# A change to a kernel

A Trainium2 kernel in raw Bass. Each change is traced through the code before it is run; then its result is given, and at the end why.

## The inputs

From the reference program:

~~~python
D_MODEL = 1024
BATCH = 1
SEQ = 512
DEPTH = 1
CHUNK = 64
Q_BLOCK = 128
HEAD_DIM = 64
N_HEADS_SPARSE = 8
N_HEADS_SB = 8
W_SPARSE = N_HEADS_SPARSE * HEAD_DIM
W_SB = N_HEADS_SB * HEAD_DIM
N_IDX_HEADS = 8
IDX_DIM = 64
INDEX_TOPK = 256
N_BUCKETS = 32
MAX_DISTANCE = 128
D_FF = -(-8 * D_MODEL // (3 * 256)) * 256
RMS_EPS = 1e-6
IN_SIZES = (W_SPARSE, W_SPARSE, W_SPARSE,
            N_IDX_HEADS * IDX_DIM, IDX_DIM, N_IDX_HEADS,
            W_SB, W_SB, W_SB,
            D_MODEL, D_MODEL)
IN_WIDTH = sum(IN_SIZES)
kernel_name = 'hybrid_dsa_stickbreaking_block'
_drawn_inputs = setup_inputs
def setup_inputs(seed: int = 0) -> dict:
    key = jax.random.key(seed)
    ks = jax.random.split(key, 16)
    f32 = jnp.float32
    def w(k, shape, fan_in):
        return jax.random.normal(k, shape, f32) * fan_in ** -0.5
    def gain(k):
        return 1.0 + 0.05 * jax.random.normal(k, (DEPTH, D_MODEL), f32)
    return {
        'x': jax.random.normal(ks[0], (BATCH, SEQ, D_MODEL), f32),
        'w_in': w(ks[1], (DEPTH, D_MODEL, IN_WIDTH), D_MODEL),
        'w_branch_sparse': w(ks[2], (DEPTH, W_SPARSE, D_MODEL), W_SPARSE),
        'w_branch_sb': w(ks[3], (DEPTH, W_SB, D_MODEL), W_SB),
        'w_out': w(ks[4], (DEPTH, D_MODEL, D_MODEL), D_MODEL),
        'w_gate_up': w(ks[5], (DEPTH, D_MODEL, 2 * D_FF), D_MODEL),
        'w_down': w(ks[6], (DEPTH, D_FF, D_MODEL), D_FF),
        'g_pre_mix': gain(ks[7]),
        'g_post_mix': gain(ks[8]),
        'g_pre_ffn': gain(ks[9]),
        'g_post_ffn': gain(ks[10]),
        'rel_bias': 0.5 * jax.random.normal(ks[11], (N_BUCKETS, N_HEADS_SPARSE), f32),
    }
def setup_inputs(seed=0):
    import zlib
    import numpy as np
    out = dict(_drawn_inputs(seed))
    spreads = {}
    factors = {}
    for name, (base, spread) in spreads.items():
        noise = np.random.default_rng([zlib.crc32(name.encode()), seed]).standard_normal(out[name].shape)
        drawn = base * np.exp(spread * noise) if base else spread * noise
        out[name] = __import__('jax').numpy.asarray(drawn.astype(out[name].dtype))
    for name, factor in factors.items():
        out[name] = (out[name] * factor).astype(out[name].dtype)
    return out
~~~

## The kernel

This version passes the check below. Parts that the changes do not touch are left out, as marked.

~~~python
import math
from contextlib import ExitStack
import numpy as np
import concourse.bass as bass
from concourse import mybir
F32 = mybir.dt.float32
F32R = mybir.dt.float32r
ACT = mybir.ActivationFunctionType
ALU = mybir.AluOpType
P = 128
D, S = 1024, 512
KC = D // P
TB = S // P
HD = 64
HEADS = 8
# ... lines 16 to 18 left out
FF = -(-8 * D // (3 * 256)) * 256
FC = FF // P
EPS = 1e-6
BUCKETS, MAX_DISTANCE = 32, 128
W = HEADS * HD
# ... lines 24 to 29 left out
KW = HD + HEADS
WARM = 14
RING = 4
T_QKB = 0
T_V = T_QKB + 2
# ... lines 35 to 41 left out
T_DOWN = T_UP + 2 * FC
T_END = T_DOWN + FC
PACK = {4: 0, 3: 512, 1: 896, 2: 1024}
TRI = 1280
ALL = 2 * HEADS
FILL = T_BR - T_FILL
GATES = T_GA - T_FILL
READ = PAIRS + 2
LAST = 4
REPLACED = -3.4e38
OUTSIDE = -3.0e38
MASKED = -1.0e30
FIRST_FILL = 16
STEPS = (5, 8, 1)
ROUNDS = TOPK // 8
FIRST_ROUNDS = 11
def fill_range(i, part):
    first = FIRST_FILL + i * sum(STEPS) + sum(STEPS[:part])
# ... lines 60 to 62 left out
def t5_bucket(rel):
    half = BUCKETS // 2
# ... lines 65 to 70 left out
def bias_runs():
    runs = []
    for e in range(383):
        b = t5_bucket(e - 255)
        if runs and runs[-1][0] == b:
            runs[-1][2] = e + 1
        else:
            runs.append([b, e, e + 1])
    runs[-1][2] = 384
    return runs
def build(nc, first, gain_cols, first_kw, x, w_in, w_branch_sparse, w_branch_sb, w_out, w_gate_up, w_down,
          g_pre_mix, g_post_mix, g_pre_ffn, g_post_ffn, rel_bias, out):
    ctx = ExitStack()
    def sem(name):
        return ctx.enter_context(nc.semaphore(name))
    top = [0]
    def sb(name, cols, dt=F32, rows=P):
        shape = [rows] + (list(cols) if isinstance(cols, (list, tuple)) else [cols])
        t = nc.alloc_sbuf_tensor_at(name, shape, dt, offset=base + top[0])
        top[0] += -(-int(np.prod(shape[1:])) * 4 // 32) * 32
        return t
    base = -(-nc.sbuf_base // 512) * 512
    h_hi, h_lo = sb("h_hi", [KC, S], F32R), sb("h_lo", [KC, S], F32R)
    raw = sb("raw", [4, 1024])
# ... lines 95 to 104 stand in the diff
    rel_t = sb("rel_t", BUCKETS, rows=HEADS)
    rel_far = sb("rel_far", 1, rows=HEADS)
    g_cols = sb("g_cols", KC)
    top[0] = zone1 = -(-top[0] // 512) * 512
    proj = sb("proj", [16, S])
    v_tok = sb("v_tok", [TB, 1024])
    heads_out = top[0]
    o_hi, o_lo = sb("o_hi", [KC, S], F32R), sb("o_lo", [KC, S], F32R)
    score = sb("score", TRI)
    zone2 = top[0]
    e_buf = sb("e_buf", [2, TRI])
# ... lines 116 to 123 left out
    end = top[0]
    top[0] = zone2
    x_in = sb("x_in", [TB, D])
    qi_twice, qi_lo = sb("qi_twice", [HEADS, S], F32R), sb("qi_lo", [HEADS, S], F32R)
    ki_at = top[0]
    ki_both, ki_hi = sb("ki_both", S, F32R), sb("ki_hi", S, F32R)
    kw_raw = sb("kw_raw", [KC, KW])
# ... lines 131 to 136 stand in the diff
    top[0] = w_hi_at + 4 * D
    one_row = sb("one_row", P, rows=1)
    top[0] = w_hi_at + 4 * 3 * D
    g_in = sb("g_in", D, rows=1)
    top[0] = zone2 - 4 * TRI
    kw_hi, kw_lo = sb("kw_hi", [KC, KW], F32R), sb("kw_lo", [KC, KW], F32R)
    assert top[0] <= zone2
    top[0] = zone1
    xg_hi = sb("xg_hi", [KC, S], F32R)
    after_xg = top[0]
    xf = sb("xf", [RING, 1024])
    xg_lo = sb("xg_lo", [KC, S], F32R)
    top[0] = after_xg
    wv_hi, wv_lo = sb("wv_hi", [LAST, 1024], F32R), sb("wv_lo", [LAST, 1024], F32R)
    top[0] = heads_out
# ... lines 152 to 158 stand in the diff
    ends = sb("ends", TRI)
    top[0] = zone1
    wo_hi, wo_lo = sb("wo_hi", [LAST, D], F32R), sb("wo_lo", [LAST, D], F32R)
    wu_hi, wu_lo = sb("wu_hi", [2, D], F32R), sb("wu_lo", [2, D], F32R)
    top[0] = zone1
    wd_hi, wd_lo = sb("wd_hi", [LAST, D], F32R), sb("wd_lo", [LAST, D], F32R)
    top[0] = zone1
    act = sb("act", [FC, S])
    d_hi, d_lo = sb("d_hi", [2, S], F32R), sb("d_lo", [2, S], F32R)
    silu = sb("silu", [2, S])
    y_buf = sb("y_buf", [TB, D])
    g_mix_row, g_out_row, g_ffn_row = sb("g_mix_row", D), sb("g_out_row", D), sb("g_ffn_row", D)
    assert top[0] <= zone2
    top[0] = zone2
    m_hi, m_lo = sb("m_hi", [KC, S], F32R), sb("m_lo", [KC, S], F32R)
    x1 = sb("x1", [TB, D])
    end = max(end, top[0])
    ps = ctx.enter_context(nc.psum_tensor("ps", [P, 8, 512], F32))
    flat = ps[:, :, :].rearrange("p b n -> p (b n)")
    def bank(b, cols=512):
        return ps[:, b, 0:cols]
# ... lines 180 to 184 left out
    def z(s, a, b):
        return flat[:, Z[s] + a:Z[s] + b]
    f_dram = nc.dram_tensor("f_dram", (HEADS, 384), F32, kind="Internal").ap()
    f_copies = nc.dram_tensor("f_copies", (HEADS, P, 384), F32, kind="Internal").ap()
    def sems(*names):
        return [sem(n) for n in names]
    x_in_got, x1_in = sems(*(f"x_in_got{t}" for t in range(TB))), sems(*(f"x1_in{t}" for t in range(TB)))
    small_in, kw_in, g_cols_in, g_row_in = sems("small_in", "kw_in", "g_cols_in", "g_row_in")
    first_in = sems(*(f"first_in{c}" for c in range(KC)))
    xg_hi_done, xg_lo_done, wq_hi0_done, wq_hi_done, wq_lo_done = sems(
        "xg_hi_done", "xg_lo_done", "wq_hi0_done", "wq_hi_done", "wq_lo_done")
    chunk_done, qi_rest_done = sems("chunk_done", "qi_rest_done")
# ... lines 197 to 212 stand in the diff
    qk_hi_done, q_lo_done, k_lo_done = sems("qk_hi_done", "q_lo_done", "k_lo_done")
    v_hi_done, v_lo_done, scores_done = sems("v_hi_done", "v_lo_done", "scores_done")
    out_done, o_hi_done, o_lo_done = sems("out_done", "o_hi_done", "o_lo_done")
    att_rest_done, att_out_done = sems("att_rest_done", "att_out_done")
    ends_done, keep_done, beta_done, scan_done = sems("ends_done", "keep_done", "beta_done", "scan_done")
    a_hi_done, a_lo_done = sems("a_hi_done", "a_lo_done")
    bias_mask_done, logits_done, neg_max_done, exp_done = sems("bias_mask_done", "logits_done", "neg_max_done", "exp_done")
    p_inv_done, probs_done, probs_turned = sems("p_inv_done", "probs_done", "probs_turned")
    sigmoid_done, gated, mixed, summed = sems("sigmoid_done", "gated", "mixed", "summed")
    m_hi_done, m_lo_done = sems("m_hi_done", "m_lo_done")
    silu_done, act_done, d_hi_done, d_lo_done = sems("silu_done", "act_done", "d_hi_done", "d_lo_done")
# ... lines 224 to 233 left out
    def _(sp):
# ... lines 235 to 251 left out
        def pair(d, j, src, first=None):
# ... lines 253 to 258 left out
            for u in range(2):
                dst, s = src(raw[:, at((d % 2) * 2 + u), :], j, u)
                sp.dma_start(dst, s).then_inc(raw_in, 16)
        def cols(w, first, step_j, step_u):
# ... lines 263 to 317 left out
        sp.wait_ge(m_lo_done, KC)
        sp.dma_start(g_mix_row[:, :], g_post_mix[0:1, :].partition_broadcast(P)).then_inc(g_mix_in, 16)
        sp.dma_start(x1[:, 0, :], x_rows[:, 0, :]).then_inc(x1_in[0], 16)
        sp.dma_start(g_ffn_row[:, :], g_pre_ffn[0:1, :].partition_broadcast(P)).then_inc(g_ffn_in, 16)
        sp.dma_start(x1[:, 1, :], x_rows[:, 1, :]).then_inc(x1_in[1], 16)
        pair(T_UP // 2, 0, cols(wup, 0, P, FF))
        for t in (2, 3):
            sp.dma_start(x1[:, t, :], x_rows[:, t, :]).then_inc(x1_in[t], 16)
        pair(T_UP // 2 + 1, 1, cols(wup, 0, P, FF))
        sp.dma_start(g_out_row[:, :], g_post_ffn[0:1, :].partition_broadcast(P)).then_inc(g_out_in, 16)
        with sp.Fori(2, FC) as j:
            pair(j + T_UP // 2, j, cols(wup, 0, P, FF))
        loop(T_DOWN, FC // 2, rows(w_down[0]))
        for t in range(TB - 1):
# ... lines 332 to 338 stand in the diff
    @block.tensor
    def _(pe):
        mm = nc.tensor.matmul
        def weights(t):
            pe.wait_ge(w_hi_done, t + 1)
            pe.wait_ge(w_lo_done, t + 1)
        def chunk_mms(acc, slot, c, first, last, a_hi_, a_lo_, hi=w_hi, lo=w_lo):
# ... lines 346 to 350 left out
        def proj_part(acc, slot, c0, c1, hi=w_hi, lo=w_lo):
# ... lines 352 to 354 left out
        def proj_blocks(i, t0, t1):
            hi, lo = (w_hi, w_lo) if i < 2 else (wu_hi, wu_lo)
# ... lines 357 to 360 left out
        def token_block(t, slot, act_hi_, act_lo_, first, last, hi=w_hi, lo=w_lo):
# ... lines 362 to 366 left out
        def token_tile(slot, act_hi_, act_lo_, first, last, order=range(TB), before=None, signal=None,
                       hi=w_hi, lo=w_lo):
            for i, t in enumerate(order):
                if before:
                    before(i)
                ins = token_block(t, slot, act_hi_, act_lo_, first, last, hi, lo)
# ... lines 373 to 381 stand in the diff
                if before:
                    before(t, i)
                ins = token_block(t, i, *acts[i], False, i == LAST - 1, hi, lo)
                if t == TB - 1:
                    ins.then_inc(tile_done, 1)
                elif i == LAST - 1:
# ... lines 388 to 393 stand in the diff
            ins.then_inc(block_turned, 1)
        def first_part(k, tile, u, t0, t1):
            if t0 == 0:
                weights(tile + u)
            pe.wait_ge(h_lo_done, k * TB + t1)
            ins = proj_blocks(u, t0, t1)
            if t1 == TB:
                ins.then_inc(tile_done, 1)
# ... lines 402 to 409 left out
        pe.wait_ge(const, 2)
# ... lines 411 to 444 left out
        def indexer_scores(h):
# ... lines 446 to 448 left out
            if h == 0:
                pe.wait_ge(qi_rest_done, 1)
                pe.wait_ge(ki_halves_done, 3)
# ... lines 452 to 454 left out
            for b in (3, 2, 1):
                n, rows = (b + 1) * P, slice(b * P, (b + 1) * P)
                dst = z(s, PACK[b + 1], PACK[b + 1] + n)
# ... lines 458 to 460 left out
        def heads_b_steps(first, end):
            for s in range(first, end):
                u, c = s // KC, s % KC
                if c == 0:
                    weights(T_QKB + u)
                    pe.wait_ge(qi_rest_done, u + 1)
                ins = proj_part(bank(u), u, c, c + 1)
# ... lines 468 to 474 stand in the diff
                     ident[HD:KW, HD:KW], start=True, stop=True)
        ins.then_inc(wi_done, 1)
        steps = (4, 8, 11, 14, 16)
        for j in range(PAIRS):
            heads_b_steps(steps[j], steps[j + 1])
            indexer_scores(2 * j)
            indexer_scores(2 * j + 1)
        def v_banks(i):
            if i == 0:
                pe.wait_ge(acc_free, PAIRS + 2)
            else:
                pe.wait_ge(idx_relu, min(HEADS, HEADS - 2 + i))
        for c in range(KC):
            weights(T_V + c)
            hi, lo, slot = value_slot(c)
            ins = token_tile(slot, h_hi[:, c, :], h_lo[:, c, :], c == 0, c == KC - 1,
                             order=(0, 3, 1, 2) if c == 0 else range(TB),
                             before=v_banks if c == 0 else None,
                             signal=v_done if c == KC - 1 else None, hi=hi, lo=lo)
            ins.then_inc(tile_done, 1)
        def fill(first, end):
            for s in range(first, end):
                k, c = s // KC, s % KC
                if c == 0:
# ... lines 499 to 501 left out
                    else:
                        pe.wait_ge(acc_free, READ + k - 1)
                hi, lo, slot = fill_slot(k)
                ins = proj_part(bank(k % 2), slot, c, c + 1, hi, lo)
                if c == KC - 1:
                    ins.then_inc(tile_done, 1)
        def scores(i):
# ... lines 509 to 515 left out
            elif i <= HEADS:
                pe.wait_ge(beta_done, i)
            else:
                pe.wait_ge(logits_done, i - HEADS)
            for b in (3, 2, 0, 1):
                n, a = (b + 1) * P, PACK[b + 1]
# ... lines 522 to 532 stand in the diff
            if i:
                pe.wait_ge(att_out_done, i)
            else:
                pe.wait_ge(va_kept, TB)
                pe.wait_ge(vb_kept, TB)
# ... lines 538 to 585 left out
        for c in range(KC // 2):
            pe.wait_ge(m_lo_done, c + 1)
            weights(T_OUT + c)
            token_tile(c % 2, m_hi[:, c, :], m_lo[:, c, :], c == 0, False,
                       order=(0, 2, 1, 3) if c == 0 else range(TB),
                       before=out_banks if c == 0 else None).then_inc(tile_done, 1)
# ... lines 592 to 602 left out
        def up(j):
            for u in range(2):
                for g in range(2):
# ... lines 606 to 608 left out
                    proj_part(bank(2 * u + g), g, 0, KC).then_inc(tile_done, 1)
        with pe.Fori(1, FC // 2) as j:
            up(j)
        def activations(c):
            pe.wait_ge(d_hi_done, c + 1)
            pe.wait_ge(d_lo_done, c + 1)
        def down(c, u, first, order=range(TB), before=None):
            weights(c + T_DOWN)
            activations(c)
            token_tile(u, d_hi[:, u, :], d_lo[:, u, :], first, False, order=order, before=before).then_inc(tile_done, 1)
        def down_banks(i):
            if i == 0:
                pe.wait_ge(act_done, 1 + FC)
            if i == TB - 1:
                pe.wait_ge(act_done, 2 + FC)
        down(0, 0, True, order=(0, 2, 3, 1), before=down_banks)
        down(1, 1, False)
        with pe.Fori(1, (FC - LAST) // 2) as j:
# ... lines 627 to 633 stand in the diff
        def split(d, u):
            sc.wait_ge(raw_in, d * 32 + 32)
            if not isinstance(d, int) or d >= 1:
                sc.wait_ge(tile_done, d * 2 + (u - 1))
            run(w_hi[:, at(u), :], raw[:, at((d % 2) * 2 + u), :], ACT.Copy).then_inc(w_hi_done, 1)
        def read_out(t, u, slot, scale):
            sc.wait_ge(tile_done, t + 1)
            run(proj[:, at(slot), :], ps[:, at(u), :], ACT.Copy, scale=scale).then_inc(acc_free, 1)
        def split_qk(i):
            g, h = i // 2, i % 2
            r = slice(HD * h, HD * h + HD)
            sc.wait_ge(acc_free, 2 * g + (PAIRS + 2))
            if i >= 2:
                sc.wait_ge(scores_done, i - 1)
            run(q_twice[r, h, :], proj[r, 2 * g, :], ACT.Copy).then_inc(qk_hi_done, 1)
            run(k_both[r, h, :], proj[r, 2 * g + 1, :], ACT.Copy).then_inc(qk_hi_done, 1)
            o = slice(HD - HD * h, P - HD * h)
            run(q_twice[o, h, :], proj[r, 2 * g, :], ACT.Copy).then_inc(qk_hi_done, 1)
        def split_v(g):
# ... lines 653 to 656 left out
            first = (g * P + W) % (2 * W)
            run(v_both[:, :, :, 0:HD], v_tok[:, :, first:first + P].rearrange("p t (h d) -> p h t d", h=2),
                ACT.Copy).then_inc(v_hi_done, 1)
        def square(k, t, src, dst):
            run(dst, src, ACT.Square, accum_out=sumsq[:, k * TB + t:k * TB + t + 1]).then_inc(squared[k], 1)
        def root(k, t):
            i = slice(k * TB + t, k * TB + t + 1)
            sc.wait_ge(var_done[k], t + 1)
            run(std[:, i], var[:, i], ACT.Sqrt).then_inc(root_done[k], 1)
# ... lines 666 to 694 left out
        run(kw_hi[:, :, :], kw_raw[:, :, :], ACT.Copy).then_inc(kw_hi_done, 1)
        split(T_QKB // 2, 0)
        split(T_QKB // 2, 1)
        def split_value(c):
            hi, _, slot = value_slot(c)
            sc.wait_ge(raw_in, (T_V + c) // 2 * 32 + 32)
            if c >= LAST:
                sc.wait_ge(tile_done, T_V + c - LAST + 1 - 2 if c < LAST + 2 else T_V + c - 1)
            run(hi[:, slot, :], raw[:, (T_V + c) % 4, :], ACT.Copy).then_inc(w_hi_done, 1)
        sc.wait_ge(xg_lo_done, KC)
        sc.wait_ge(wq_lo_done, KC)
        split_value(0)
        split_value(1)
# ... lines 708 to 715 stand in the diff
                run(qi_twice[r, 2 * t + h, :], ps[r, t, :], ACT.Copy).then_inc(qi_hi_done, 1)
                run(qi_twice[o, 2 * t + h, :], ps[r, t, :], ACT.Copy).then_inc(qi_hi_done, 1)
        split_value(2)
        split_value(3)
        def keep_sb(j, u, first):
            read_out(first + u, u, j * 2 + u, HD ** -0.5 if u == 0 else 1.0)
        for h in range(HEADS):
# ... lines 723 to 727 left out
            run(relu_buf[:, s, PACK[2]:TRI], z(1 - s, PACK[2], TRI), ACT.Relu, scale=HD ** -0.5).then_inc(idx_relu, 1)
# ... lines 729 to 743 left out
        def split_fill(k):
            hi, _, slot = fill_slot(k)
            sc.wait_ge(raw_in, (T_FILL + k) // 2 * 32 + 32)
            sc.wait_ge(tile_done, T_FILL + k - 2)
            run(hi[:, slot, :], raw[:, (T_FILL + k) % 4, :], ACT.Copy).then_inc(w_hi_done, 1)
        def tile_end(k):
            sc.wait_ge(tile_done, T_FILL + k + 1)
# ... lines 751 to 757 left out
            run(proj[:, slot, :], bank(k % 2), ACT.Copy,
                scale=HD ** -0.5 if k < GATES and k % 2 == 0 else 1.0).then_inc(acc_free, 1)
            if k + 3 < FILL + 2:
                split_fill(k + 3)
        def tiles(first, end):
            for k in tiles_ended(first, end):
                tile_end(k)
        def keep_and_break(i):
# ... lines 766 to 775 stand in the diff
            for b in (3, 2, 0, 1):
                e = e_buf[:, h, PACK[b + 1]:PACK[b + 1] + (b + 1) * P]
                ins = run(e, e, ACT.Exp, bias=neg_max[:, h, b:b + 1], accum_out=p_sum[:, h, b:b + 1])
            ins.then_inc(exp_done, 1)
        def turned_hi(i):
            sc.wait_ge(probs_turned, i + 1)
            run(a_hi[:, :], z(1, 0, TRI), ACT.Copy).then_inc(a_hi_done, 1)
        def att_rest_of(i):
# ... lines 784 to 786 left out
            run(att_rest[:, :], ps[HD:P, 5, :], ACT.Copy).then_inc(att_rest_done, 1)
        def out_hi(i):
            r, chunk = slice(HD * (i % 2), HD * (i % 2) + HD), (i // 2 + PAIRS) % KC
            sc.wait_ge(att_out_done, i + 1)
            run(o_hi[r, chunk, :], att_out[r, :], ACT.Copy).then_inc(o_hi_done, 1)
        def gate(slot):
            sc.wait_ge(acc_free, READ + GATES + slot + 1)
            run(proj[:, slot, :], proj[:, slot, :], ACT.Sigmoid).then_inc(sigmoid_done, 1)
# ... lines 795 to 828 left out
        split(T_OUT // 2, 1)
        split(T_OUT // 2 + 1, 0)
        split(T_OUT // 2 + 1, 1)
        for c in range(KC // 2, KC):
# ... lines 833 to 847 stand in the diff
        def first_norm(t):
            square_out(t)
            root(1, t)
        def second_norm(t):
            square_x1(t)
            root(2, t)
        first_norm(0)
        for u in range(2):
            sc.wait_ge(raw_in, T_UP // 2 * 32 + 32)
            sc.wait_ge(tile_done, T_OUT + KC // 2 - 1 + u)
            run(w_hi[:, u, :], raw[:, (T_UP + u) % 4, :], ACT.Copy).then_inc(w_hi_done, 1)
# ... lines 859 to 861 left out
        for u in range(2):
            run(wu_hi[:, u, :], raw[:, (T_UP + 2 + u) % 4, :], ACT.Copy).then_inc(w_hi_done, 1)
# ... lines 864 to 883 left out
        for u in range(2):
            sc.wait_ge(tile_done, T_UP + u + 1)
            run(w_hi[:, u, :], raw[:, (T_UP + u) % 4, :], ACT.Copy).then_inc(w_hi_done, 1)
            if u == 0:
                run(silu[:, 0, :], bank(0), ACT.Silu).then_inc(silu_done, 1)
        sc.wait_ge(tile_done, T_UP + 3)
        run(silu[:, 1, :], bank(2), ACT.Silu).then_inc(silu_done, 1)
# ... lines 891 to 899 left out
        sc.wait_ge(d_lo_done, 2 * LAST)
        for i in range(LAST):
            c = FC - LAST + i
            sc.wait_ge(raw_in, (T_DOWN + c) // 2 * 32 + 32)
# ... lines 904 to 912 stand in the diff
        nc.gpsimd.memset(one_row[:, :], 1.0).then_inc(const, 1)
        nc.gpsimd.memset(ident[:, :], 0.0).then_inc(const_gp, 1)
        gp.wait_ge(const_gp, 1)
        nc.gpsimd.affine_select(ident[:, :], ident[:, :], pattern=[[-1, P]], base=0, channel_multiplier=1,
                                compare_op=ALU.not_equal, fill=1.0).then_inc(const, 1)
        def split(d, u):
            gp.wait_ge(w_hi_done, d * 2 + (u + 1))
            nc.gpsimd.tensor_tensor(w_lo[:, at(u), :], raw[:, at((d % 2) * 2 + u), :], w_hi[:, at(u), :], sub).then_inc(w_lo_done, 1)
        def split_qk(i, tiles):
            g, h = i // 2, i % 2
            r = slice(HD * h, HD * h + HD)
            gp.wait_ge(w_lo_done, tiles)
            gp.wait_ge(q_lo_done, i + 2)
            gp.wait_ge(qk_hi_done, 3 * i + 1)
            nc.gpsimd.tensor_tensor(q_lo[r, h, :], proj[r, 2 * g, :], q_twice[r, h, :], sub).then_inc(q_lo_done, 1)
            gp.wait_ge(q_lo_done, i + 3)
        def split_v(g):
            gp.wait_ge(v_hi_done, g + 1)
            first = (g * P + W) % (2 * W)
            nc.gpsimd.tensor_tensor(v_both[:, :, :, HD:P], v_tok[:, :, first:first + P].rearrange("p t (h d) -> p h t d", h=2),
                                    v_both[:, :, :, 0:HD], sub).then_inc(v_lo_done, 1)
# ... lines 934 to 954 left out
        for c in range(KC):
            rest_wq(c)
            if c == KC - 1:
                gp.wait_ge(h_hi_done, TB)
                gp.wait_ge(wq_lo_done, KC)
                nc.gpsimd.memset(zeros8[:, :], 0.0).then_inc(const_gp, 1)
                gp.wait_ge(const_gp, 2)
            if c == 3:
                gp.wait_ge(wq_lo_done, c + 1)
                for h in range(2):
                    if h:
                        gp.wait_ge(qi_lo_zeroed, h)
                    nc.gpsimd.memset(qi_lo[HD - HD * h:P - HD * h, h::2, :].bitcast(F32), 0.0).then_inc(qi_lo_zeroed, 1)
                gp.wait_ge(qi_lo_zeroed, 2)
        split(T_QKB // 2, 0)
        split(T_QKB // 2, 1)
        def split_value(c):
# ... lines 972 to 1005 stand in the diff
        split_v(0)
        def split_fill(k):
            hi, lo, slot = fill_slot(k)
            gp.wait_ge(w_hi_done, T_FILL + k + 1)
            nc.gpsimd.tensor_tensor(lo[:, slot, :], raw[:, (T_FILL + k) % 4, :], hi[:, slot, :], sub).then_inc(w_lo_done, 1)
        def tiles(first, end):
            for k in tiles_ended(first, end):
# ... lines 1013 to 1019 left out
        for i in range(ALL):
            first, end = fill_range(i, 0)
# ... lines 1022 to 1042 left out
        for c in range(KC // 2, KC):
            gp.wait_ge(w_hi_done, T_OUT + c + 1)
            nc.gpsimd.tensor_tensor(wo_lo[:, c - KC // 2, :], raw[:, (T_OUT + c) % 4, :], wo_hi[:, c - KC // 2, :],
                                    sub).then_inc(w_lo_done, 1)
        split(T_UP // 2, 0)
        split(T_UP // 2, 1)
        for u in range(2):
            gp.wait_ge(w_hi_done, T_UP + u + 3)
            nc.gpsimd.tensor_tensor(wu_lo[:, u, :], raw[:, (T_UP + 2 + u) % 4, :], wu_hi[:, u, :], sub).then_inc(w_lo_done, 1)
        with gp.Fori(T_UP // 2 + 2, (T_END - LAST) // 2) as d:
            for u in range(2):
                split(d, u)
        gp.wait_ge(d_lo_done, 4 * LAST)
        for i in range(LAST):
# ... lines 1057 to 1065 stand in the diff
        sub = ALU.subtract
        def variance(k, t):
            i = slice(k * TB + t, k * TB + t + 1)
            ve.wait_ge(squared[k], t + 1)
            ts(var[:, i], sumsq[:, i], 1.0 / D, EPS, ALU.mult, ALU.add).then_inc(var_done[k], 1)
        def inverse(k, t):
            i = slice(k * TB + t, k * TB + t + 1)
            ve.wait_ge(root_done[k], t + 1)
            nc.vector.reciprocal(rstd[:, i], std[:, i]).then_inc(inverse_done[k], 1)
            ve.wait_ge(inverse_done[k], t + 1)
        def scale_rows(k, t, dst, src, gain):
            inverse(k, t)
            stt(dst, src, rstd[:, k * TB + t:k * TB + t + 1], gain, ALU.mult, ALU.mult).then_inc(x_normed, 1)
        def rest_turned(k, t):
            ve.wait_ge(h_hi_done, k * TB + t + 1)
            b = 2 * t if k else 4
            tt(h_lo[:, :, t * P:(t + 1) * P], flat[:, b * 512:(b + 2) * 512].rearrange("p (c n) -> p c n", n=P),
               h_hi[:, :, t * P:(t + 1) * P], sub).then_inc(h_lo_done, 1)
        ve.sem_inc(act_done, 2)
        def rest_x(c):
            ve.wait_ge(xg_hi_done, c + 1)
            stt(xg_lo[:, c, :], xf[:, c % RING, 0:S], g_cols[:, c:c + 1], xg_hi[:, c, :], ALU.mult, sub).then_inc(xg_lo_done, 1)
# ... lines 1088 to 1102 left out
                rest_turned(0, c - TB)
        ve.wait_ge(kw_hi_done, 1)
        tt(kw_lo[:, :, :], kw_raw[:, :, :], kw_hi[:, :, :], sub).then_inc(kw_lo_done, 1)
        ve.wait_ge(small_turned, 1)
        far = t5_bucket(-MAX_DISTANCE - 1)
# ... lines 1108 to 1124 stand in the diff
                    ins = ts(w_tok[:, b, :], ps[:, 7, b * HEADS:(b + 1) * HEADS], rstd[:, b:b + 1], None, ALU.mult)
                ins.then_inc(w_tok_done, 1)
            ve.wait_ge(qi_hi_done, 4 * t + 4)
            ve.wait_ge(qi_lo_zeroed, 2)
            for h in range(2):
# ... lines 1130 to 1139 stand in the diff
            for b in (3, 2, 1):
                a, n = PACK[b + 1], (b + 1) * P
                src, w = relu_buf[:, h % 2, a:a + n], w_tok[:, b, h:h + 1]
                if h == 0:
                    ins = ts(score[:, a:a + n], src, w, None, ALU.mult)
# ... lines 1145 to 1149 left out
        def k_rest(i):
# ... lines 1151 to 1153 left out
            tt(k_both[o, h, :], proj[r, 2 * g + 1, :], k_both[r, h, :], sub).then_inc(k_lo_done, 1)
# ... lines 1155 to 1193 left out
        def logits_and_max(i):
# ... lines 1195 to 1206 left out
            ts(neg_max[:, h, :], row_max[:, h, :], -1.0, None, ALU.mult).then_inc(neg_max_done, 1)
# ... lines 1208 to 1216 left out
        def turned_lo(i):
            ve.wait_ge(a_hi_done, i + 1)
            tt(a_lo[:, :], z(1, 0, TRI), a_hi[:, :], sub).then_inc(a_lo_done, 1)
        def sum_out(i):
            r = slice(HD * (i % 2), HD * (i % 2) + HD)
            ve.wait_ge(att_rest_done, i + 1)
            if 2 <= i:
                ve.wait_ge(o_lo_done, i - 1)
            tt(att_out[r, :], ps[0:HD, 5, :], att_rest[:, :], ALU.add).then_inc(att_out_done, 1)
        def rest_out(i):
            r, chunk = slice(HD * (i % 2), HD * (i % 2) + HD), (i // 2 + PAIRS) % KC
# ... lines 1228 to 1233 stand in the diff
        best_eight(FIRST_ROUNDS)
        k_rest(2)
        for i in range(ALL):
            if i + 1 < HEADS:
# ... lines 1238 to 1256 left out
        for c in range(KC):
            u = c % 2
            ve.wait_ge(sigmoid_done, 2 * c + 2 if c else 3)
            ve.wait_ge(tile_done, T_BR + c + 1)
            tt(proj[:, c, :], proj[:, c, :], bank(4 * u + 2), ALU.mult).then_inc(gated, 1)
            tt(proj[:, KC + c, :], proj[:, KC + c, :], bank(4 * u + 3), ALU.mult).then_inc(mixed, 1)
            ve.wait_ge(gated, c + 1)
            ve.wait_ge(mixed, c + 1)
            tt(proj[:, c, :], proj[:, c, :], proj[:, KC + c, :], ALU.add).then_inc(summed, 1)
            ve.wait_ge(summed, c + 1)
# ... lines 1267 to 1291 stand in the diff
        for t in range(2):
            out_sum(t)
            sum_x1(t)
            second_norm(t)
# ... lines 1296 to 1305 left out
        def up(j):
            for u in range(2):
                ve.wait_ge(silu_done, j * 2 + (u + 1))
                ve.wait_ge(tile_done, j * 4 + (T_UP + 2 * u + 2))
                tt(act[:, at(j * 2 + u), :], silu[:, at(u), :], ps[:, 2 * u + 1:2 * u + 2, :], ALU.mult).then_inc(act_done, 1)
        def rest_act(j):
            for u in range(2):
                ve.wait_ge(d_hi_done, j * 2 + (u + 1))
                tt(d_lo[:, at(u), :], act[:, at(j * 2 + u), :], d_hi[:, at(u), :], sub).then_inc(d_lo_done, 1)
# ... lines 1315 to 1317 left out
        up(FC // 2 - 1)
        with ve.Fori(1, (FC - LAST) // 2) as j:
            rest_act(j)
        for i in range(LAST):
            c = FC - LAST + i
            ve.wait_ge(d_hi_done, c + 1)
            tt(h_lo[:, i, :], act[:, c, :], h_hi[:, i, :], sub).then_inc(d_lo_done, 1)
# ... lines 1325 to 1341 stand in the diff
def kernel(**inputs):
    import concourse.bacc as bacc
    from concourse.bass_utils import run_bass_kernel_spmd
    nc = bacc.Bacc("TRN2", target_bir_lowering=False, num_devices=1)
    arrays, args = {}, []
    w = np.asarray(inputs["w_in"][0])
    laid = {"first": np.concatenate([np.asarray(inputs["x"][0]).T, w[:, COL_QI:COL_QI + W]], axis=1).reshape(KC, P, 2 * S),
# ... lines 1349 to 1360 left out
~~~

## The check

Each version is built for the chip and then run in the instruction-level simulator with its race detector on. The run must end, and the outputs must be finite and agree with the reference within bounds. A version can fail by a data race, a semaphore race, a deadlock, NaN or inf, wrong values, a read of memory that it has not written, or a refusal by the build. The simulator fills memory that was never written with NaN and refuses most reads of bytes that still belong to an earlier tile.

## Change 1, to the kernel above

~~~diff
--- before.py
+++ after.py
@@ -95,10 +95,8 @@
     w_hi_at = top[0]
     w_hi, w_lo = sb("w_hi", [2, 1024], F32R), sb("w_lo", [2, 1024], F32R)
     ident = sb("ident", P)
-    big_ident = sb("big_ident", P, F32R)
-    neg_tri = sb("neg_tri", [2, P], F32R)
     rel_in_rows = sb("rel_in_rows", HEADS, rows=BUCKETS)
-    sumsq, var, std, rstd = (sb(n, 4 * TB) for n in ("sumsq", "var", "std", "rstd"))
+    sumsq, var, std, rstd = (sb(n, 4 * TB + 1) for n in ("sumsq", "var", "std", "rstd"))
     max8 = sb("max8", [3, 8])
     w_tok = sb("w_tok", [TB, HEADS])
     row_max, neg_max, p_sum, p_inv = (sb(n, [2, TB]) for n in ("row_max", "neg_max", "p_sum", "p_inv"))
@@ -131,6 +129,7 @@
     assert top[0] <= end
     top[0] = zone2
     wi_t = sb("wi_t", S)
+    top[0] = zone2 + 4 * 2 * TRI
     f_bias, zeros8 = sb("f_bias", 384, rows=HEADS), sb("zeros8", 384, rows=HEADS)
     top[0] = ki_at
     x_square = sb("x_square", D)
@@ -152,7 +151,6 @@
     wq_hi, wq_lo = sb("wq_hi", [KC, S], F32R), sb("wq_lo", [KC, S], F32R)
     top[0] = heads_out
     relu_buf = sb("relu_buf", [2, TRI])
-    tri_f = sb("tri_f", [2, P])
     top[0] = heads_out
     keep_buf = sb("keep_buf", TRI)
     top[0] = heads_out + 4 * KC * S
@@ -197,16 +195,16 @@
     g_mix_in, g_ffn_in, g_out_in, wsb_in = sems("g_mix_in", "g_ffn_in", "g_out_in", "wsb_in")
     f_out, stored, toep_in = sem("f_out"), sem("stored"), sems("toep_in0", "toep_in1")
     raw_in, w_hi_done, w_lo_done, tile_done = sems("raw_in", "w_hi_done", "w_lo_done", "tile_done")
-    acc_free = sem("acc_free")
+    acc_free, x1_kept = sems("acc_free", "x1_kept")
     squared, var_done, root_done, inverse_done = (
         sems(*(f"{n}{k}" for k in range(4))) for n in ("squared", "var_done", "root_done", "inverse_done"))
     x_normed, block_turned, h_hi_done, h_lo_done = sems("x_normed", "block_turned", "h_hi_done", "h_lo_done")
     block_done, y_normed, x1_done = sems("block_done", "y_normed", "x1_done")
-    y_done = sems("y_done0", "y_done1")
-    const, const_gp, const_ve, tri_in = sems("const", "const_gp", "const_ve", "tri_in")
+    y_done, half_var = sems("y_done0", "y_done1"), sem("half_var")
+    const, const_gp, edges_done = sems("const", "const_gp", "edges_done")
     small_turned, far_kept, small_kept, gain_spread = sems("small_turned", "far_kept", "small_kept", "gain_spread")
     kw_hi_done, kw_lo_done, kw_done, wi_done, w_tok_done = sems("kw_hi_done", "kw_lo_done", "kw_done", "wi_done", "w_tok_done")
-    ki_hi_done, ki_halves_done, qi_hi_done, qi_lo_zeroed = sems("ki_hi_done", "ki_halves_done", "qi_hi_done", "qi_lo_zeroed")
+    wi_t_done, ki_hi_done, ki_halves_done, qi_hi_done, qi_lo_zeroed = sems("wi_t_done", "ki_hi_done", "ki_halves_done", "qi_hi_done", "qi_lo_zeroed")
     idx_scores, idx_relu, idx_summed = sems("idx_scores", "idx_relu", "idx_summed")
     round_max, round_replaced, mask_done, far_masked = sems("round_max", "round_replaced", "mask_done", "far_masked")
     v_done, va_kept, vb_kept = sems("v_done", "va_kept", "vb_kept")
@@ -332,7 +330,7 @@
             sp.wait_ge(y_done[t // 2], t % 2 + 1)
             sp.dma_start(out_rows[:, t, :], x1[:, t, :]).then_inc(stored, 16)
         for n in range(2):
-            sp.wait_ge(y_done[n], 3 - n)
+            sp.wait_ge(y_done[1], 2 + n)
             half = slice(n * 512, (n + 1) * 512)
             sp.dma_start(out_rows[:, TB - 1, half], x1[:, TB - 1, half]).then_inc(stored, 16)
         sp.wait_ge(stored, 16 * (TB + 1))
@@ -373,9 +371,16 @@
                 if signal is not None and i < TB - 1:
                     ins.then_inc(signal, 1)
             return ins
-        def block_by_block(end, hi, lo, acts, ready, before=None, lead=LAST):
+        def block_in_halves(t, hi, lo, acts):
+            for n in range(2):
+                for i, (a_h, a_l) in enumerate(acts):
+                    for p, (a, w) in enumerate(((a_h, hi), (a_h, lo), (a_l, hi))):
+                        ins = mm(bank(2 * t + n), a[:, t * P:(t + 1) * P], w[:, i, n * 512:(n + 1) * 512],
+                                 start=False, stop=i == LAST - 1 and p == 2)
+                ins.then_inc(tile_done if n else block_done, 1)
+        def block_by_block(end, hi, lo, acts, ready, before=None, lead=LAST, blocks=TB):
             steps = [(t, i) for part in ((0, lead), (lead, LAST)) for t in range(2) for i in range(*part)]
-            for t, i in steps + [(t, i) for t in range(2, TB) for i in range(LAST)]:
+            for t, i in steps + [(t, i) for t in range(2, blocks) for i in range(LAST)]:
                 if t == 0:
                     weights(end - LAST + i)
                     ready(i)
@@ -388,6 +393,7 @@
                     ins.then_inc(block_done, 1)
         def turn(k, t, src):
             pe.wait_ge(x_normed, k * TB + t + 1)
+            pe.wait_ge(x1_kept, t + 1)
             for c in range(KC):
                 ins = nc.tensor.transpose(bank(2 * t + c // 4)[:, c % 4 * P:(c % 4 + 1) * P],
                                           src[:, t, c * P:(c + 1) * P], ident[:, :])
@@ -468,7 +474,7 @@
                 if c == KC - 1:
                     ins.then_inc(tile_done, 1)
         heads_b_steps(0, 4)
-        pe.wait_ge(ki_hi_done, 2)
+        pe.wait_ge(wi_t_done, 1)
         pe.wait_ge(small_kept, 1)
         for t in range(TB):
             ins = mm(ps[:, 7, t * HEADS:(t + 1) * HEADS], wi_t[HD:KW, t * P:(t + 1) * P],
@@ -522,11 +528,7 @@
                 mm(z(0, a, a + n), q_twice[:, h, b * P:(b + 1) * P], k_both[:, h, 0:n], start=b > 0, stop=False,
                    skip_group_check=True)
                 ins = mm(z(0, a, a + n), q_lo[:, h, b * P:(b + 1) * P], k_both[:, h, 0:n], start=False,
-                         stop=i >= HEADS, skip_group_check=True)
-            if i < HEADS:
-                for a, n in ((PACK[4] + 3 * P, 1), (PACK[3] + 2 * P, 2), (PACK[2] + P, 1)):
-                    ins = mm(z(0, a, a + n * P), big_ident[:, :], neg_tri[:, 0:n, :].rearrange("p t n -> p (t n)"),
-                             start=False, stop=True, skip_group_check=True)
+                         stop=True, skip_group_check=True)
             ins.then_inc(scores_done, 1)
         def turn_probs(i):
             pe.wait_ge(probs_done, i + 1)
@@ -627,7 +629,8 @@
             for u in range(2):
                 down(j * 2 + u, u, False)
         block_by_block(T_END, wd_hi, wd_lo, [(h_hi[:, i, :], h_lo[:, i, :]) for i in range(LAST)],
-                       lambda i: activations(FC - LAST + i), lead=2)
+                       lambda i: activations(FC - LAST + i), lead=2, blocks=TB - 1)
+        block_in_halves(TB - 1, wd_hi, wd_lo, [(h_hi[:, i, :], h_lo[:, i, :]) for i in range(LAST)])
     @block.scalar
     def _(sc):
         run = nc.scalar.activation
@@ -708,8 +711,7 @@
         for t in range(PAIRS):
             if t == 2:
                 sc.wait_ge(kw_done, 1)
-                run(ki_hi[0:HD, :], ps[0:HD, 6, :], ACT.Copy).then_inc(ki_hi_done, 1)
-                run(wi_t[HD:KW, :], ps[HD:KW, 6, :], ACT.Copy, scale=float(HEADS) ** -0.5).then_inc(ki_hi_done, 1)
+                run(wi_t[HD:KW, :], ps[HD:KW, 6, :], ACT.Copy, scale=float(HEADS) ** -0.5).then_inc(wi_t_done, 1)
             sc.wait_ge(chunk_done, KC)
             for h in range(2):
                 r, o = slice(HD * h, HD * h + HD), slice(HD - HD * h, P - HD * h)
@@ -766,10 +768,16 @@
             sc.wait_ge(scores_done, i + 1)
             if i:
                 sc.wait_ge(probs_done, i)
-            run(keep_buf[:, :], z(0, 0, TRI), ACT.Sigmoid, scale=-1.0).then_inc(keep_done, 1)
+            for b in (3, 2, 0, 1):
+                a, n = PACK[b + 1], (b + 1) * P - 1
+                ins = run(keep_buf[:, a:a + n], z(0, a, a + n), ACT.Sigmoid, scale=-1.0)
+            ins.then_inc(keep_done, 1)
             if i >= 2:
                 sc.wait_ge(probs_turned, i - 1)
-            run(e_buf[:, i % 2, :], z(0, 0, TRI), ACT.Sigmoid).then_inc(beta_done, 1)
+            for b in (3, 2, 0, 1):
+                a, n = PACK[b + 1], (b + 1) * P - 1
+                ins = run(e_buf[:, i % 2, a:a + n], z(0, a, a + n), ACT.Sigmoid)
+            ins.then_inc(beta_done, 1)
         def softmax(i):
             sc.wait_ge(neg_max_done, i - HEADS + 1)
             h = i % 2
@@ -833,15 +841,18 @@
             sc.wait_ge(raw_in, (T_OUT + c) // 2 * 32 + 32)
             sc.wait_ge(m_lo_done, KC)
             run(wo_hi[:, c - KC // 2, :], raw[:, (T_OUT + c) % 4, :], ACT.Copy).then_inc(w_hi_done, 1)
+        def two_banks(t):
+            return ps[:, 2 * t:2 * t + 2, :].rearrange("p b n -> p (b n)")
         def square_sum(k, t, end_tile, blocks):
             if t < TB - 1:
                 sc.wait_ge(block_done, blocks + t + 1)
             else:
                 sc.wait_ge(tile_done, end_tile)
-            square(k, t, ps[:, 2 * t:2 * t + 2, :].rearrange("p b n -> p (b n)"), y_buf[:, t, :])
+            square(k, t, two_banks(t), y_buf[:, t, :])
         def square_x1(t):
             sc.wait_ge(x1_done, t + 1)
-            square(2, t, x1[:, t, :], y_buf[:, t, :])
+            square(2, t, two_banks(t), y_buf[:, t, :])
+            run(x1[:, t, :], two_banks(t), ACT.Copy).then_inc(x1_kept, 1)
         nc.scalar.preload_act_table(ACT.Sqrt)
         def square_out(t):
             square_sum(1, t, T_OUT + KC, 0)
@@ -904,9 +915,17 @@
             run(wd_hi[:, i, :], raw[:, (T_DOWN + c) % 4, :], ACT.Copy).then_inc(w_hi_done, 1)
             run(h_hi[:, i, :], act[:, c, :], ACT.Copy).then_inc(d_hi_done, 1)
         nc.scalar.preload_act_table(ACT.Sqrt)
-        for t in range(TB):
+        for t in range(TB - 1):
             square_sum(3, t, T_END, TB - 1)
             root(3, t)
+        for n in range(2):
+            if n == 0:
+                sc.wait_ge(block_done, 2 * (TB - 1) + 1)
+            else:
+                sc.wait_ge(tile_done, T_END - LAST + 1)
+            k = 4 * TB - 1 + n
+            run(silu[:, n, :], bank(2 * TB - 2 + n), ACT.Square, accum_out=sumsq[:, k:k + 1]).then_inc(squared[3], 1)
+        root(3, TB - 1)
     @block.gpsimd
     def _(gp):
         sub = ALU.subtract
@@ -972,34 +991,31 @@
             hi, lo, slot = value_slot(c)
             gp.wait_ge(w_hi_done, T_V + c + 1)
             nc.gpsimd.tensor_tensor(lo[:, slot, :], raw[:, (T_V + c) % 4, :], hi[:, slot, :], sub).then_inc(w_lo_done, 1)
+        gp.wait_ge(small_kept, 1)
+        for b, first, last in bias_runs():
+            ins = nc.gpsimd.tensor_scalar(f_bias[:, first:last], zeros8[:, first:last], rel_t[:, b:b + 1], None, ALU.add)
+        ins.then_inc(f_out, 1)
+        gp.wait_ge(chunk_done, KC)
+        nc.gpsimd.memset(ends[:, :], 0.0).then_inc(ends_done, 1)
         split_value(0)
         split_value(1)
-        gp.wait_ge(w_lo_done, T_V + 2)
-        gp.wait_ge(chunk_done, KC)
-        nc.gpsimd.memset(tri_f[:, :, :], -1.0).then_inc(const_gp, 1)
-        gp.wait_ge(const_gp, 3)
-        nc.gpsimd.affine_select(tri_f[:, :, :], tri_f[:, :, :], pattern=[[0, 2], [1, P]], base=0, channel_multiplier=-1,
-                                compare_op=ALU.is_ge, fill=0.0).then_inc(tri_in, 1)
-        gp.wait_ge(tri_in, 1)
-        nc.gpsimd.memset(ends[:, :], 0.0).then_inc(ends_done, 1)
         gp.wait_ge(ends_done, 1)
         for b in range(TB):
-            last = PACK[b + 1] + (b + 1) * P - 1
-            ins = nc.gpsimd.memset(ends[:, last:last + 1], 1.0)
+            own = PACK[b + 1] + b * P
+            ins = nc.gpsimd.affine_select(ends[:, own:own + P], ends[:, own:own + P], pattern=[[-1, P]], base=0,
+                                          channel_multiplier=1, compare_op=ALU.not_equal, fill=1.0)
         ins.then_inc(ends_done, 1)
-        split_value(2)
-        split_value(3)
         gp.wait_ge(idx_summed, HEADS)
         gp.wait_ge(ends_done, 2)
-        gp.wait_ge(w_lo_done, T_V + LAST)
+        gp.wait_ge(w_lo_done, T_V + 2)
         for h in range(2):
             if h:
                 gp.wait_ge(q_lo_done, h)
             nc.gpsimd.memset(q_lo[HD - HD * h:P - HD * h, h, :].bitcast(F32), 0.0).then_inc(q_lo_done, 1)
         gp.wait_ge(q_lo_done, 2)
-        split_qk(0, T_V + LAST)
-        split_qk(1, T_V + LAST)
-        for c in range(LAST, KC):
+        split_qk(0, T_V + 2)
+        split_qk(1, T_V + 2)
+        for c in range(2, KC):
             split_value(c)
         split(T_FILL // 2, 0)
         split(T_FILL // 2, 1)
@@ -1057,9 +1073,9 @@
             t = T_END - LAST + i
             gp.wait_ge(w_hi_done, t + 1)
             nc.gpsimd.tensor_tensor(wd_lo[:, i, :], raw[:, t % 4, :], wd_hi[:, i, :], sub).then_inc(w_lo_done, 1)
-        for t, cols in ((0, D), (1, D), (TB - 1, 512)):
+        for t in range(2):
             gp.wait_ge(y_normed, TB + t + 1)
-            nc.gpsimd.tensor_tensor(x1[:, t, 0:cols], x1[:, t, 0:cols], y_buf[:, t, 0:cols], ALU.add).then_inc(y_done[0], 1)
+            nc.gpsimd.tensor_tensor(x1[:, t, :], x1[:, t, :], y_buf[:, t, :], ALU.add).then_inc(y_done[0], 1)
     @block.vector
     def _(ve):
         stt, tt, ts = nc.vector.scalar_tensor_tensor, nc.vector.tensor_tensor, nc.vector.tensor_scalar
@@ -1108,17 +1124,14 @@
         nc.vector.tensor_copy(rel_far[:, :], ps[0:HEADS, 7, far:far + 1]).then_inc(far_kept, 1)
         ve.wait_ge(far_kept, 1)
         ts(rel_t[:, :], ps[0:HEADS, 7, 0:BUCKETS], rel_far[:, 0:1], None, sub).then_inc(small_kept, 1)
-        ve.wait_ge(const_gp, 2)
-        ve.wait_ge(small_kept, 1)
-        for b, first, last in bias_runs():
-            ins = ts(f_bias[:, first:last], zeros8[:, first:last], rel_t[:, b:b + 1], None, ALU.add)
-        ins.then_inc(f_out, 1)
         for t in range(PAIRS):
             if t == 2:
-                ve.wait_ge(ki_hi_done, 2)
+                ve.wait_ge(kw_done, 1)
+                nc.vector.tensor_copy(ki_hi[0:HD, :], ps[0:HD, 6, :]).then_inc(ki_hi_done, 1)
+                nc.vector.tensor_copy(ki_both[0:HD, :], ps[0:HD, 6, :]).then_inc(ki_halves_done, 1)
+                nc.vector.tensor_copy(ki_hi[HD:P, :], ps[0:HD, 6, :]).then_inc(ki_halves_done, 1)
+                ve.wait_ge(ki_hi_done, 1)
                 tt(ki_both[HD:P, :], ps[0:HD, 6, :], ki_hi[0:HD, :], sub).then_inc(ki_halves_done, 1)
-                nc.vector.tensor_copy(ki_both[0:HD, :], ki_hi[0:HD, :]).then_inc(ki_halves_done, 1)
-                nc.vector.tensor_copy(ki_hi[HD:P, :], ki_hi[0:HD, :]).then_inc(ki_halves_done, 1)
             if t == PAIRS - 1:
                 ve.wait_ge(wi_done, 1)
                 for b in range(TB):
@@ -1130,10 +1143,6 @@
                 r = slice(HD * h, HD * h + HD)
                 ins = tt(qi_lo[r, 2 * t + h, :], ps[r, t, :], qi_twice[r, 2 * t + h, :], sub)
             ins.then_inc(qi_rest_done, 1)
-        ve.wait_ge(tri_in, 1)
-        nc.vector.tensor_copy(neg_tri[:, :, :], tri_f[:, :, :]).then_inc(const_ve, 1)
-        ve.wait_ge(const, 2)
-        ts(big_ident[:, :], ident[:, :], -MASKED, None, ALU.mult).then_inc(const_ve, 1)
         ve.wait_ge(w_tok_done, 1)
         for h in range(HEADS):
             ve.wait_ge(idx_relu, h + 1)
@@ -1228,6 +1237,12 @@
             ve.wait_ge(o_hi_done, i + 1)
             ve.wait_ge(o_lo_done, i)
             tt(o_lo[r, chunk, :], att_out[r, :], o_hi[r, chunk, :], sub).then_inc(o_lo_done, 1)
+        for b in range(TB):
+            last = PACK[b + 1] + (b + 1) * P - 1
+            nc.vector.memset(e_buf[:, :, last:last + 1], 0.0)
+            ins = nc.vector.memset(keep_buf[:, last:last + 1], 0.0)
+        ins.then_inc(edges_done, 1)
+        ve.wait_ge(edges_done, 1)
         ve.wait_ge(ends_done, 2)
         kept_after(0)
         break_probs(0)
@@ -1267,25 +1282,25 @@
             nc.vector.tensor_copy(m_hi[:, c, :], proj[:, c, :]).then_inc(m_hi_done, 1)
             ve.wait_ge(m_hi_done, c + 1)
             tt(m_lo[:, c, :], proj[:, c, :], m_hi[:, c, :], sub).then_inc(m_lo_done, 1)
-        def scale_sum(k, norm, t, gain):
+        def two_banks(t):
+            return ps[:, 2 * t:2 * t + 2, :].rearrange("p b n -> p (b n)")
+        def scale_sum(dst, norm, t, gain):
             inverse(norm, t)
-            stt(y_buf[:, t, :], ps[:, 2 * t:2 * t + 2, :].rearrange("p b n -> p (b n)"),
-                rstd[:, norm * TB + t:norm * TB + t + 1], gain[:, :], ALU.mult, ALU.mult).then_inc(y_normed, 1)
-        def residual(k, t, done):
-            ve.wait_ge(y_normed, k * TB + t + 1)
-            tt(x1[:, t, :], x1[:, t, :], y_buf[:, t, :], ALU.add).then_inc(done, 1)
+            stt(dst, two_banks(t), rstd[:, norm * TB + t:norm * TB + t + 1], gain[:, :],
+                ALU.mult, ALU.mult).then_inc(y_normed, 1)
         ve.wait_ge(g_mix_in, 16)
         ve.wait_ge(g_ffn_in, 16)
         def scale_out(t):
-            scale_sum(0, 1, t, g_mix_row)
+            scale_sum(two_banks(t), 1, t, g_mix_row)
         def norm_x1(t):
-            scale_rows(2, t, y_buf[:, t, :], x1[:, t, :], g_ffn_row[:, :])
+            scale_rows(2, t, y_buf[:, t, :], two_banks(t), g_ffn_row[:, :])
         def out_sum(t):
             variance(1, t)
             scale_out(t)
         def sum_x1(t):
             ve.wait_ge(x1_in[t], 16)
-            residual(0, t, x1_done)
+            ve.wait_ge(y_normed, t + 1)
+            tt(two_banks(t), two_banks(t), x1[:, t, :], ALU.add).then_inc(x1_done, 1)
         def second_norm(t):
             variance(2, t)
             norm_x1(t)
@@ -1325,17 +1340,23 @@
         ve.wait_ge(g_out_in, 16)
         for t in range(TB - 1):
             variance(3, t)
-            scale_sum(1, 3, t, g_out_row)
-        residual(1, TB - 2, y_done[1])
-        variance(3, TB - 1)
-        inverse(3, TB - 1)
-        t, i = TB - 1, 3 * TB + TB - 1
-        for n in range(2):
-            half = slice(n * 512, (n + 1) * 512)
-            stt(y_buf[:, t, half], bank(2 * t + n), rstd[:, i:i + 1], g_out_row[:, half], ALU.mult, ALU.mult).then_inc(y_normed, 1)
+            scale_sum(y_buf[:, t, :], 3, t, g_out_row)
+        ve.wait_ge(x1_kept, TB)
+        ve.wait_ge(y_normed, TB + TB - 1)
+        tt(x1[:, TB - 2, :], x1[:, TB - 2, :], y_buf[:, TB - 2, :], ALU.add).then_inc(y_done[1], 1)
+        t, i = TB - 1, 4 * TB - 1
+        halves = [slice(n * 512, (n + 1) * 512) for n in range(2)]
+        ve.wait_ge(squared[3], TB)
+        tt(y_buf[:, t, halves[0]], bank(2 * t), g_out_row[:, halves[0]], ALU.mult).then_inc(y_normed, 1)
+        ts(var[:, i + 1:i + 2], sumsq[:, i:i + 1], 1.0 / D, EPS, ALU.mult, ALU.add).then_inc(half_var, 1)
+        ve.wait_ge(half_var, 1)
+        ve.wait_ge(squared[3], TB + 1)
+        ts(var[:, i:i + 1], sumsq[:, i + 1:i + 2], 1.0 / D, var[:, i + 1:i + 2], ALU.mult, ALU.add).then_inc(var_done[3], 1)
+        tt(y_buf[:, t, halves[1]], bank(2 * t + 1), g_out_row[:, halves[1]], ALU.mult).then_inc(y_normed, 1)
+        inverse(3, t)
         ve.wait_ge(y_normed, 2 * TB + 1)
-        half = slice(512, D)
-        tt(x1[:, t, half], x1[:, t, half], y_buf[:, t, half], ALU.add).then_inc(y_done[1], 1)
+        for half in halves:
+            stt(x1[:, t, half], y_buf[:, t, half], rstd[:, i:i + 1], x1[:, t, half], ALU.mult, ALU.add).then_inc(y_done[1], 1)
     ctx.close()
 _INS = ["x", "w_in", "w_branch_sparse", "w_branch_sb", "w_out", "w_gate_up", "w_down",
         "g_pre_mix", "g_post_mix", "g_pre_ffn", "g_post_ffn", "rel_bias"]
~~~

### Trace

1. Hunks in order.
   - `big_ident`, `neg_tri` and `tri_f` go; the four stat tensors grow to 17 columns.
   - `f_bias`/`zeros8` move to `zone2 + 4 * 2 * TRI`.
   - New semaphores: `x1_kept`, `half_var`, `edges_done`, `wi_t_done`.
   - SP's last two stores wait on `y_done[1]`.
   - PE: `block_in_halves`, `blocks=`, an `x1_kept` wait in `turn`, a `wi_t_done` wait, and the mask matmuls are removed.
   - ACT: the `ki_hi` copy goes; the sigmoids skip each last column; there is an x1 copy from PSUM and half squares into `silu`.
   - Pool: it builds `f_bias`, gives `ends` a diagonal, and puts `split_value(2)`/`(3)` after `split_qk`; its last half add goes.
   - DVE: ki copies, edge memsets, the residual in PSUM and a new tail.

2. Layout. Each stat tensor takes 68 bytes, padded to 96, so 128 bytes are added against 512 + 1024 removed. `f_bias` covers zone2+10240..11776 and `zeros8` 11776..13312. Beneath lie `x_in` blocks 2 and 3. The `zeros8` memset waits `h_hi_done` TB, which follows every transpose of `x_in`, and `f_bias` is written later on the same queue. `e_buf` ends at 10240, so edge writes no longer touch `f_bias`. The later tenants of 10240.. are in omitted lines 116 to 123, so nothing printed shows a clash.

3. `f_bias` on Pool. It needs `zeros8` (`gp.wait_ge(const_gp, 2)` stands after the memset) and `rel_t` (`small_kept` 1). Its rows are 0..7, one Q7 core, and its operands are all SBUF. `f_out` still reaches 1. Does the earlier `small_kept` wait close a cycle? DVE reaches it after `kw_hi_done` and `small_turned`, and ACT's kw copy precedes the split of T_QKB. No Pool value split is needed for it.

4. ki copies. DVE waits `kw_done`, reads ps[0:64, 6], and raises `ki_hi_done` to 1 and `ki_halves_done` to 1, 2, 3. PE's indexer waits 3. The subtraction waits `ki_hi_done` 1. ACT reads ps[64:72, 6] and raises `wi_t_done`; PE waits for it before the wi transposes. ACT and DVE may now read bank 6 together. The Trainium skill's PSUM page puts the conflict at bank × 32-partition quadrant; DVE has quadrants 0 and 1, ACT quadrant 2, so this is clear.

5. Pool reordering. `split_qk(0)` now precedes value tiles 2 and 3. Could ACT need V2 or V3 before `qk_hi_done`? `split_value(4)` waits `tile_done` 1, (5) waits 2, (6) waits 2+6-1 = 7. Count 7 includes V4, which Pool split after `split_qk(1)` even before the change, so ACT's first two `split_qk` calls must already precede (6). `idx_summed` 8 needs the T_QKB tiles and indexer matmuls, both ahead of V on PE. The `w_lo_done` target T_V+2 = 4 equals two QKB plus two value increments. No cycle follows from the printed lines.

6. Causal mask. `ends` is zeroed, then the own blocks at 384, 768, 896 and 1152 get 1 where p = j. Last columns are 511, 895, 1023, 1279; `keep_buf` and both `e_buf` slots are zeroed there. A reversed scan then sees keep 0 and ends 0 at a segment's end, giving 0, stays 0 down to the diagonal, becomes 1 there, and multiplies keeps below it. A probability beta[j] times the state of j+1 is beta·1 at diag-1 and 0 from the diagonal up. For p = 127 the diagonal is the last column, where beta is 0. The scan lines are omitted; a max form agrees with this result.

7. Edge memsets. `keep_buf` overlays `relu_buf`, whose last readers are earlier on DVE, after the awaited `idx_relu` and before DVE's own wait for `idx_summed` `HEADS`. `e_buf` overlays `wi_t`, whose PE reads precede `wi_done`, which DVE awaited. ACT writes 511, 383, 127 and 255 columns, never the edge. DVE waits `edges_done` 1 before `kept_after(0)`. `o_hi` chunks for heads 0..7 are 4..7, starting at byte 8192, beyond `keep_buf`'s 5120.

8. Scores. With order b = 3, 2, 0, 1, block 0 shares the second bank without start; its bits were cleared by b = 2, so it overwrites. The last product now carries stop, and `scores_done` still follows it.

9. Post-mix residual. `stt` reads PSUM, an SBUF scalar and gain; `tt` reads PSUM and `x1`: one PSUM tensor input each, fp32 output. DVE waits `inverse_done` after the squares, and `y_normed` t+1 before the add. ACT waits `x1_done`, squares, copies to `x1`, then takes the root. DVE's `norm_x1` waits `root_done`, behind that copy on ACT's strict FIFO, so the two do not share the banks at once. `turn` waits both `x_normed` and `x1_kept` t+1 before overwriting banks 2t and 2t+1.

10. Would `turn` with k = 0 hang on `x1_kept`? `rest_turned` reads bank 4 for k = 0, while `turn` always writes banks 2t. Hence the printed helper fits only k = 1, and four increments meet its four waits.

11. Down projection tail. `block_by_block` with blocks=3 covers t = 0, 1, 2; `block_done` goes 3 to 6. Half 0 makes 7 = 2·3+1, which ACT awaits; half 1 raises `tile_done` to T_END-LAST+1, also as awaited. Starts came from `down(0, 0, True)`. While PE fills bank 7, ACT and then DVE read bank 6.

12. Tail numbers. Squares go to columns 15 and 16; `squared[3]` reaches 4 then 5. var[16] = s15/D + EPS, then var[15] = s16/D + var[16], with `half_var` between. `var_done[3]` is 3+1 = 4, which `root(3,3)` needs. `y_normed` is 4+3+2 = 9 = 2·TB+1. `y_done[1]` gives 1 (t = 2), 2 and 3, matching SP. Pool's two adds give `y_done[0]` 2. `x1` for t = 3 holds the ACT copy; `x1_kept` TB is awaited.

13. `silu` as junk output: its DVE readers precede the `d_lo_done` values that ACT awaited. For Pool's x1 reads, `x1_kept` reached PE before the turns, and the later chain through the down matmuls and `y_normed` carries it.

14. Nothing printed fails. The riskiest new access is DVE writing PSUM banks 2t/2t+1 between ACT's reads and PE's transposes; `pe.wait_ge(x1_kept, t + 1)` with the `x_normed` wait closes it. What stays uncertain is the unseen tenants after `e_buf` and the unseen scan. The forecast is a pass.

Verdict before the run: it passes the check (chance of passing: 77 in 100).

### Result

The version passed the check. It also gave the right result on a Trainium2 chip.

## Why change 1 passed

A near version failed with a data race:

~~~text
RaceCondition: Single-core race (core 0)
WRITE(e_buf_74) without proper synchronization with prior op READ(zeros8_95) which is Pool instruction #22, but this WRITE is only synchronized with Pool instructions through #21.
Prior Instruction I-4468 :  PL TensorScalarPtr wait:S[small_kept]>=1 out=[dt.float32@f_bias_94_set:[[384, 8], [1, 165]]] in=[dt.float32@zeros8_95_set:[[384, 8], [1, 165]], dt.float32@rel_t_66_set+15:[[32, 8], [1, 1]]] op0=AluOpType.add reverse0=False op1=AluOpType.bypass reverse1=False apply_transpose=False is_tensor_scalar_addr=False is_scalar_tensor_tensor=False is_tensor_tensor_scan=False negate_second_output=False 
[cut]
~~~

From that version to this one:

~~~diff
--- before.py
+++ after.py
@@ -130,4 +130,5 @@
     top[0] = zone2
     wi_t = sb("wi_t", S)
+    top[0] = zone2 + 4 * 2 * TRI
     f_bias, zeros8 = sb("f_bias", 384, rows=HEADS), sb("zeros8", 384, rows=HEADS)
     top[0] = ki_at
~~~

The easiest place to break is the space that `f_bias` and `zeros8` shared with `e_buf` before the change. The change moves the `bias_runs()` loop from DVE to Pool and adds DVE memsets of `e_buf[:, :, last:last + 1]`. DVE used to do the bias work itself, so DVE's own later waits, such as `ve.wait_ge(w_tok_done, 1)`, covered it.

In the near version the two tensors followed `wi_t` at zone2: `f_bias` on bytes 2048 to 3584 and `zeros8` on 3584 to 5120. `e_buf` covers 0 to 10240. The message names a `zeros8` read by the first bias run, `[1, 165]`, as Pool #22, bytes 3584 to 4244, against an `e_buf` write ordered only through Pool #21. The writer is cut off; likely it is the first edge memset, b = 0, column 1023, slot 0, bytes 4092 to 4096. No printed DVE wait before the memsets is shown to follow that read.

The line `top[0] = zone2 + 4 * 2 * TRI` moves both tensors to bytes 10240 to 13312, beyond `e_buf`, so that pair has no shared byte. The older tenant, `x_in` blocks 2 and 3, is closed before the `zeros8` memset by `gp.wait_ge(h_hi_done, TB)`. The rule, that shared bytes which one engine reads and another writes need proper synchronization, comes from the message; the placement is in the code. The chip result was also right.

The trace in hindsight. The forecast was right. Step 2 decided it: it placed both tensors past the end of `e_buf` at 10240 and said edge writes no longer touch `f_bias`. It did not name the `zeros8` read that the near version's message shows, and step 14 ranked the PSUM residual above this place. One sentence of step 2 is false: it puts the later tenants of 10240 in the left-out lines, but the printed `m_hi`, at zone2 with 16384 bytes, also covers 10240 to 13312, and the step names no order for it. Steps 2, 6 and 10 rested on left-out lines: the tenants after `e_buf`, the scan, and the first-phase transposes, which step 10 inferred from `b = 2 * t if k else 4`. The pass settles these doubts for the simulator, and the separate chip run gave the right result.

To carry over. When work on a buffer moves to another engine, list by bytes every later tenant of that buffer and find the wait that orders each, since an order once given by one engine's own waits is lost with the move.
